# A change to a kernel

A Trainium2 kernel in raw Bass. Each change is traced through the code before it is run; then its result is given, and at the end why.

## The inputs

From the reference program:

~~~python
D_MODEL = 1024
BATCH = 1
SEQ = 256
DEPTH = 2
D_RNN = D_MODEL
N_LRU_BLOCKS = 8
LRU_BLOCK = D_RNN // N_LRU_BLOCKS
CONV_WIDTH = 4
CONV_PAD_LEFT = 1
LRU_C = 8.0
HEAD_DIM = 64
HEADS_PER_GROUP = 4
WINDOWS = (128, 512, 2048)
DILATIONS = (1, 4, 16)
N_GROUPS = len(WINDOWS)
N_ATT_HEADS = N_GROUPS * HEADS_PER_GROUP
ATT_WIDTH = N_ATT_HEADS * HEAD_DIM
ATT_OUT = HEADS_PER_GROUP * HEAD_DIM
ROT_DIM = HEAD_DIM // 4
ROPE_THETA = 500000.0
BAND_BLOCK = 64
N_BRANCHES = 2
IN_WIDTH = 2 * D_RNN + 3 * ATT_WIDTH + N_BRANCHES * D_MODEL
D_FF = 2816
N_EXPERTS = 8
TOP_K = 2
D_EXPERT = 3584
N_DENSE = (DEPTH + 1) // 2
N_MOE = DEPTH // 2
RMS_EPS = 1e-6
kernel_name = "hybrid_rglru_dilated_attn_moe_encoder"
_drawn_inputs = setup_inputs
def setup_inputs(seed: int = 0) -> dict:
    key = jax.random.key(seed)
    ks = jax.random.split(key, 24)
    f32 = jnp.float32
    def nrm(k, shape, fan_in):
        return jax.random.normal(k, shape, f32) * (fan_in ** -0.5)
    u = jax.random.uniform(ks[10], (DEPTH, 2, D_RNN), f32, 0.9, 0.999)
    a0 = u ** (1.0 / LRU_C)
    lru_lambda = jnp.log(a0) - jnp.log1p(-a0)
    return {
        "x": jax.random.normal(ks[0], (BATCH, SEQ, D_MODEL), f32),
        "norm_mix_g": 1.0 + 0.02 * jax.random.normal(ks[1], (DEPTH, D_MODEL), f32),
        "w_in": nrm(ks[2], (DEPTH, D_MODEL, IN_WIDTH), D_MODEL),
        "conv_w": nrm(ks[3], (DEPTH, CONV_WIDTH, D_RNN), CONV_WIDTH),
        "conv_b": 0.02 * jax.random.normal(ks[4], (DEPTH, D_RNN), f32),
        "w_rgate": nrm(ks[5], (DEPTH, 2, N_LRU_BLOCKS, LRU_BLOCK, LRU_BLOCK), LRU_BLOCK),
        "b_rgate": 0.02 * jax.random.normal(ks[6], (DEPTH, 2, D_RNN), f32),
        "w_igate": nrm(ks[7], (DEPTH, 2, N_LRU_BLOCKS, LRU_BLOCK, LRU_BLOCK), LRU_BLOCK),
        "b_igate": 0.02 * jax.random.normal(ks[8], (DEPTH, 2, D_RNN), f32),
        "lru_lambda": lru_lambda,
        "w_proj_lru": nrm(ks[11], (DEPTH, D_RNN, D_MODEL), D_RNN),
        "w_proj_att": nrm(ks[12], (DEPTH, ATT_OUT, D_MODEL), ATT_OUT),
        "w_out": nrm(ks[13], (DEPTH, D_MODEL, D_MODEL), D_MODEL),
        "norm_ffn_g": 1.0 + 0.02 * jax.random.normal(ks[14], (DEPTH, D_MODEL), f32),
        "w_dense_gate": nrm(ks[15], (N_DENSE, D_MODEL, D_FF), D_MODEL),
        "w_dense_up": nrm(ks[16], (N_DENSE, D_MODEL, D_FF), D_MODEL),
        "w_dense_down": nrm(ks[17], (N_DENSE, D_FF, D_MODEL), D_FF),
        "w_router": nrm(ks[18], (N_MOE, D_MODEL, N_EXPERTS), D_MODEL),
        "w_exp_gate": nrm(ks[19], (N_MOE, N_EXPERTS, D_MODEL, D_EXPERT), D_MODEL),
        "w_exp_up": nrm(ks[20], (N_MOE, N_EXPERTS, D_MODEL, D_EXPERT), D_MODEL),
        "w_exp_down": nrm(ks[21], (N_MOE, N_EXPERTS, D_EXPERT, D_MODEL), D_EXPERT),
        "final_norm_g": 1.0 + 0.02 * jax.random.normal(ks[22], (D_MODEL,), f32),
    }
def setup_inputs(seed=0):
    import zlib
    import numpy as np
    out = dict(_drawn_inputs(seed))
    spreads = {}
    factors = {'b_rgate': 3.326, 'b_igate': 2.945, 'final_norm_g': 2.824}
    for name, (base, spread) in spreads.items():
        noise = np.random.default_rng([zlib.crc32(name.encode()), seed]).standard_normal(out[name].shape)
        drawn = base * np.exp(spread * noise) if base else spread * noise
        out[name] = __import__('jax').numpy.asarray(drawn.astype(out[name].dtype))
    for name, factor in factors.items():
        out[name] = (out[name] * factor).astype(out[name].dtype)
    return out
~~~

## The kernel

This version passes the check below. Parts that the changes do not touch are left out, as marked.

~~~python
from contextlib import ExitStack
import numpy as np
import concourse.bass as bass
from concourse import mybir
F32 = mybir.dt.float32
F32R = mybir.dt.float32r
I32 = mybir.dt.int32
ALU = mybir.AluOpType
ACT = mybir.ActivationFunctionType
AX = mybir.AxisListType
P = 128
D = 1024
KT = D // P
T = 256
TB = T // P
DEPTH = 2
CB = 512
HEADS, SLOTS, GROUPS, DH = 12, 4, 3, 64
QK = 2 * HEADS * DH
VW = HEADS * DH
WINDOWS, DILATIONS = (128, 512, 2048), (1, 4, 16)
UNITS = TB * SLOTS
F_DENSE, F_EXP, EXPERTS = 2816, 3584, 8
EPS = 1e-6
SCALE = DH ** -0.5
NEG = -1e30
PART = 2048
HALF = PART // 2
R = 6
H = 4
LAG = 2
MIXER = ([(("x", n), "n", i) for i in range(2) for n in range(2)]
# ... lines 33 to 37 left out
DSTEPS = F_DENSE // CB
ESTEPS = F_EXP // CB
E_PARTS = 6 * ESTEPS
NPASS_TOKENS = P
def dense_order():
    out = []
    for c in range(DSTEPS + 1):
        kind, parts = ("n", 2) if c < DSTEPS else ("h", 1)
        step = [((w, c), kind, i) for w in ("gate", "up") for i in range(parts)]
        out += sorted(step, key=lambda part: part[2]) if c == 0 else step
        if c:
            out += [(("down", c - 1, n), "n", 0) for n in range(2)]
    return out[:-1] + [(("down", DSTEPS, 0), "s", 0)] + out[-1:]
def expert_order():
    out = []
    for c in range(ESTEPS):
        out += [("gate", c), ("up", c)]
        if 0 < c < ESTEPS - 2:
            out += [("down", c - 1)]
    return out + [("down", c) for c in range(ESTEPS - 3, ESTEPS)]
def schedule():
    steps = []
    def norm_half(k, n):
        steps.extend([("xg", k, n), ("sq", k, n)])
# ... lines 62 to 64 left out
    for L in range(DEPTH):
        side = {}
        def at(gap, *what):
            side.setdefault(gap, []).extend(what)
        if L == 0:
            for i in range(3):
                at(1.5 + i / 2, ("rate", i))
        at(3, ("evac", ("x", 0)))
        at(4, ("tx", 0), ("evac", ("x", 1)), ("conv", 0))
        at(5, ("tx", 1), ("lg", 0, 0), ("conv", 1))
        at(6, ("evac", ("qkv", 0)), ("conv", 2), ("lg", 0, 1))
        at(7, ("conv", 3), ("lg", 0, 2))
        at(8, ("evac", ("qkv", 1)), ("lg", 0, 3))
        for (d, hf), (tanh, decay, root, scan) in zip(
                ((0, 0), (0, 1), (1, 0), (1, 1)),
                ((8, 8.5, 9.5, 10), (10.5, 11, 12, 12.5), (13.5, 14, 15, 15.5), (16, 16.5, 17, 17.5))):
            at(tanh, ("la", d, hf))
            at(decay, ("le", d, hf))
            at(root, ("lb", d, hf))
            at(scan, ("ls", d, hf))
        at(10, ("evac", ("qkv", 2)), ("rope",))
        at(12, ("evac", ("qkv", 3)), ("lg", 1, 0))
        at(12.5, ("lg", 1, 1))
        at(13, ("evac", ("qkv", 4)), ("lg", 1, 2))
        at(14.5, ("lg", 1, 3))
        at(15, ("evac", ("y", 0)))
        at(15.5, ("ty", 0))
        at(17, ("evac", ("y", 1)))
        at(17.5, ("ty", 1))
        at(18, ("tq", 0), ("tq", 1))
        at(18.5, ("tq", 2), ("tq", 3))
        at(19, ("tq", 4), ("tq", 5), ("evac", ("g1", 0)))
        for i, gap in enumerate((19.5, 20, 20.5, 21.5, 22, 22.5, 23.5, 24, 24.5, 25.5)):
            stages = [("av", i - 2), ("ap", i - 1), ("as", i)]
            at(gap, *(s for s in stages if 0 <= s[1] < UNITS))
        at(21, ("evac", ("g1", 1)), ("lf", 0))
        at(22, ("lf", 1))
        at(23, ("evac", ("g0", 0)), ("lf", 2))
        at(24, ("lf", 3))
        at(25, ("evac", ("g0", 1)))
        at(26, ("ta",))
# ... lines 106 to 148 left out
STEPS = schedule()
def tables():
# ... lines 151 to 153 left out
    for L in range(DEPTH):
# ... lines 155 to 157 left out
    for j, (key, kind, i, width) in enumerate(todo):
# ... lines 159 to 161 left out
        if key not in kinds:
# ... lines 163 to 168 left out
                    p = ring[width] % width
                    ring[width] += 1
                pair[key].append(p)
                freed[key].append(uses[p])
                uses[p] += TB
    turn, n = {}, 0
    count = {"tn": 2, "tx": 2, "ty": 2, "tq": 1, "ap": 2, "av": 1, "ta": 1, "tm": 2, "th": 2}
    for s in STEPS:
        if s[0] in count:
            turn[s] = n
            n += count[s[0]]
    return half_at, last_half, pair, freed, kinds, turn, n, 2 * len(todo)
HALF_AT, LAST_HALF, PAIR, FREED, KIND, TURN, N_TURN, N_HALF = tables()
STATIC_PARTS = N_HALF // 2
TOTAL_PARTS = STATIC_PARTS + EXPERTS * E_PARTS
assert E_PARTS % R == 0 and (2 * E_PARTS) % H == 0
C_ID, C_IOTA, C_BEFORE, C_ONES = 0, P, 2 * P, 3 * P
C_MASK = 4 * P
C_COS = C_MASK + TB * GROUPS * T
C_SIN = C_COS + TB * 8
C_LOW = C_SIN + TB * 8
C_END = C_LOW + EXPERTS * EXPERTS
V_CONVW = 0
V_CONVB = V_CONVW + DEPTH * 4 * KT
V_BR = V_CONVB + DEPTH * KT
V_BI = V_BR + DEPTH * 2 * KT
V_LAM = V_BI + DEPTH * 2 * KT
V_ROUTER = V_LAM + DEPTH * 2 * KT
V_END = V_ROUTER + KT * EXPERTS
E_AT = {key: 4 * i for i, key in enumerate(expert_order())}
E_HALVES = 2 * E_PARTS
AT_COMBINE = [E_AT["up", 0] + 2 + 4 * i for i in range(4)]
AT_SLOT = E_AT["down", 0] + 6
AT_SELECT = AT_SLOT + 2
AT_HID = [E_AT["up", c + 1] for c in range(ESTEPS - 2)] + [E_AT["down", c] for c in
                                                          range(ESTEPS - 3, ESTEPS - 1)]
AT_GATHER = [E_AT["down", ESTEPS - 2] + 2 + j for j in range(2)]
E_USE = {what: n for n, (_, what) in enumerate(sorted(
    [(h, ("combine", i)) for i, h in enumerate(AT_COMBINE)] + [(AT_SLOT, ("slot", 0))]
    + [(h, ("hid", c)) for c, h in enumerate(AT_HID)] + [(h, ("gather", j)) for j, h in enumerate(AT_GATHER)]))}
E_TURNS = len(E_USE)
assert E_TURNS % 2 == 0
def build(nc, stream, gates_w, x_in, norms, consts_in, vecs_in, out):
    with ExitStack() as ctx:
        def keep(name, shape, dt=F32, into=ctx):
            return into.enter_context(nc.sbuf_tensor(name, shape, dt))
        def sem(name):
            return ctx.enter_context(nc.semaphore(name))
# ... lines 217 to 222 left out
        xn = keep("xn", [P, TB, D])
# ... lines 224 to 226 left out
        NC = DEPTH * 2 * KT
        rate = keep("rate", [P, 3, NC])
        small = keep("small", [P, 64])
        with ExitStack() as m:
            wg = keep("wg", [P, 2, 2, KT, P], into=m)
        with ExitStack() as m:
            sm = keep("sm", [P, 2, GROUPS * T], into=m)
            pt = keep("pt", [P, 2 * GROUPS, P], into=m)
            att = keep("att", [P, TB, T], into=m)
            att_hi = keep("att_hi", [P, 2, T], F32R, m)
            att_lo = keep("att_lo", [P, 2, T], F32R, m)
        keep("wg_place", [P, 4 * KT * P])
        arena = ExitStack()
        with arena:
            qk = keep("qk", [P, TB, QK], into=arena)
            v = keep("v", [P, TB, VW], into=arena)
# ... lines 243 to 283 left out
            share = keep("share", [P, TB, EXPERTS + 2], into=m)
            most = keep("most", [P, 2], into=m)
            most_i = keep("most_i", [P, 2], I32, m)
        bank = [ctx.enter_context(nc.psum_tensor(f"bank{i}", [P, CB], F32)) for i in range(4)]
        mid = ctx.enter_context(nc.psum_tensor("mid", [P, 2, CB], F32))
        turn = [ctx.enter_context(nc.psum_tensor(f"turn{i}", [P, CB], F32)) for i in range(2)]
        def acc(p, b):
            return mid[:, b, :] if p == 2 else bank[2 * p + b][:, :]
        ident = const[:, C_ID:C_ID + P]
        iota = const[:, C_IOTA:C_IOTA + P]
        before = const[:, C_BEFORE:C_BEFORE + P]
        ones = const[:, C_ONES:C_ONES + P]
        band = const[:, C_MASK:C_COS].rearrange("p (b k) -> p b k", b=TB)
# ... lines 297 to 305 left out
        ms, sd, rstd = (small[:, 2 * i:2 * i + 2] for i in range(3))
        mx, nm, rs, rr = (small[:, 8 + 2 * i:10 + 2 * i] for i in range(4))
# ... lines 308 to 319 left out
        turned = sem("turned")
        turn_hi = sem("turn_hi")
        turn_free = [sem(f"turn_free{i}") for i in range(2)]
# ... lines 323 to 340 left out
        gelu_ready = sem("gelu_ready")
        lru_full = sem("lru_full")
        lru_hi_ready = sem("lru_hi_ready")
        lru_ready = sem("lru_ready")
        nm_ready = sem("neg_max_ready")
        p_ready = sem("probs_ready")
        merged = sem("merged")
        silu_ready = sem("silu_ready")
        xn_hi_ready = sem("xn_hi_ready")
        xn_lo_ready = sem("xn_lo_ready")
        rw_ready = sem("router_weights_ready")
        logit_full = sem("logits_full")
        logit_rows = sem("logit_rows")
# ... lines 354 to 369 left out
        def product_done(eng, key):
            eng.wait_ge(used, LAST_HALF[key])
        def bank_full(eng, idx):
            eng.wait_ge(turned, idx + 1)
        def bank_read(eng, idx):
            eng.wait_ge(turn_free[idx % 2], idx // 2 + 1)
        def split_hi(act, h, e=0):
            part = h // 2
            if h % 2 == 0:
                act.wait_ge(landed[part % R], 16 * (part // R + 1) + e * (16 * E_PARTS // R))
            if h >= H:
                act.wait_ge(used, h - H + 1 + e * 2 * E_PARTS)
            lo = (h % 2) * HALF
            nc.scalar.activation(w_hi[:, h % H, :], raw[:, part % R, lo:lo + HALF],
                                 ACT.Copy).then_inc(hi_ready, 1)
        def split_lo(dve, h, e=0):
            part = h // 2
            lo = (h % 2) * HALF
            dve.wait_ge(hi_ready, h + 1 + e * 2 * E_PARTS)
            nc.vector.tensor_tensor(w_lo[:, h % H, :], raw[:, part % R, lo:lo + HALF],
                                    w_hi[:, h % H, :].bitcast(F32), ALU.subtract).then_inc(lo_ready, 1)
        def mm3(out_, s_hi, s_lo, wh, wl, start, stop):
            nc.tensor.matmul(out_, s_hi, wh, start=start, stop=False)
            nc.tensor.matmul(out_, s_hi, wl, start=False, stop=False)
            return nc.tensor.matmul(out_, s_lo, wh, start=False, stop=stop)
        def half_of(key, part):
            return HALF_AT[key, part]
        def scans_done(L, d, hf):
            return (L * 2 + d) * KT + 4 * (hf + 1)
        def evac_value(key, n=0):
            return FREED[key][n] + TB
        def evacuated(eng, key, n=0):
            eng.wait_ge(pair_free[PAIR[key][n]], evac_value(key, n))
        def mid_before(L, use):
            lru = min(use, 8)
            at_ = use - lru
            return L * 16 + use, L * (8 * 4 + 8) + 4 * lru + at_
        def xslice(n):
            return slice(n * CB, (n + 1) * CB)
        def x_done(eng, k, n, b):
            L = (k - 1) // 2
            if k == 0:
                eng.wait_ge(s_x[n], 16)
                return
            if k % 2:
                key = (L, ("out", n))
            else:
                key = (L, ("down", DSTEPS, 0) if n == 0 else ("down", DSTEPS - 1, 1))
            eng.wait_ge(pair_free[PAIR[key][0]], FREED[key][0] + b + 1)
# ... lines 419 to 422 left out
        def _(sp):
            def load(slot_, part, group):
                sp.dma_start(raw[:, slot_, :], stream[part, :, :]).then_inc(landed[slot_], 16)
            def load_x(n):
                sp.dma_start(x[:, :, xslice(n)], x_in.rearrange("(b p) d -> p b d", p=P)[:, :, xslice(n)]
                             ).then_inc(s_x[n], 16)
# ... lines 429 to 438 left out
            for part in range(TOTAL_PARTS // R * R, TOTAL_PARTS + 1):
                sp.wait_ge(lo_ready, 2 * (part - R + 1))
                load(part % R, part, 0)
            sp.wait_ge(route_ready, 1)
# ... lines 443 to 455 left out
        def _(pool):
            def load_gain(k):
                pool.dma_start(gain[:, :], norms[k:k + 1, :].to_broadcast([P, D])).then_inc(s_gain, 16)
# ... lines 459 to 461 left out
            for s in STEPS:
# ... lines 463 to 475 left out
                elif s[0] == "rope":
                    L = s[1]
# ... lines 478 to 482 left out
                    NH = QK // DH
# ... lines 484 to 487 left out
                    W = TB * NH * 8
# ... lines 489 to 497 left out
        def _(act):
# ... lines 499 to 501 left out
            def turn_high(dst, src, idx):
                bank_full(act, idx)
                nc.scalar.activation(dst, src, ACT.Copy).then_inc(turn_hi, 1)
                hi[0] += 1
            ahead = [0]
            def split_half():
                split_hi(act, ahead[0])
                ahead[0] += 1
            def square(k, n, b, place):
                if n == 0 and b == 0 and k:
                    act.wait_ge(ms_ready, k)
                nc.scalar.activation(place, x[:, b, xslice(n)], ACT.Square,
                                     accum_out=ss[:, n, b:b + 1]).then_inc(sq_sum, 1)
            def deviation(k):
                act.wait_ge(ms_ready, k + 1)
                nc.scalar.activation(sd, ms, ACT.Sqrt).then_inc(sd_ready, 1)
            for s in STEPS:
# ... lines 519 to 542 left out
                elif kind == "evac":
# ... lines 544 to 547 left out
                    if what in ("x", "y", "qkv"):
# ... lines 549 to 558 left out
                        nc.scalar.activation(dst, acc(p, 0)[:, 0:w], ACT.Copy,
                                             scale=rstd[:, 0:1]).then_inc(pair_free[p], 1)
                    elif what in ("g0", "g1"):
                        product_done(act, key)
# ... lines 563 to 567 left out
                        for b in range(TB):
                            dst = qk[:, b, xslice(n)] if what == "g1" else sg0[:, b, xslice(n)]
                            nc.scalar.activation(dst, acc(p, b), ACT.Sigmoid,
                                                 scale=rstd[:, b:b + 1]).then_inc(pair_free[p], 1)
                    elif what == "gate":
                        product_done(act, key)
# ... lines 574 to 581 left out
                elif kind == "ty":
                    _, L, c = s
                    for k in range(2):
# ... lines 585 to 587 left out
                        nc.scalar.activation(gy[:, n:n + 2, :],
                                             turn[idx % 2][:, :].rearrange("p (n t) -> p n t", n=2),
                                             ACT.Gelu_apprx_tanh).then_inc(turn_free[idx % 2], 1)
                elif kind == "lg":
                    _, L, d, pr = s
# ... lines 593 to 600 left out
                elif kind == "la":
# ... lines 602 to 605 left out
                    else:
                        act.wait_ge(scanned, 4 * k)
                    act.wait_ge(mid_free, mid_before(L, d * 4 + 2 * hf + 1)[1] + 4)
                    for q in range(4):
                        n = 4 * hf + q
# ... lines 611 to 624 left out
                elif kind == "lb":
                    nc.scalar.activation(root[:, :, :], root[:, :, :], ACT.Sqrt).then_inc(sq_ready, 1)
                elif kind == "lf":
                    _, L, pr = s
# ... lines 629 to 631 left out
                elif kind == "tq" and s[2] % 2 == 0:
                    idx = TURN[s]
                    bank_full(act, idx)
                    act.wait_ge(scanned, scans_done(s[1], 1, 1))
                    nc.scalar.activation(qkT[:, s[2], :, :],
                                         turn[idx % 2][:, :].rearrange("p (a t) -> p a t", a=2),
                                         ACT.Copy).then_inc(turn_free[idx % 2], 1)
                elif kind == "as":
                    _, L, u = s
                    k = 8 * L + u
                    act.wait_ge(nm_ready, k + 1)
                    nc.scalar.activation(sm[:, u % 2, :], sm[:, u % 2, :], ACT.Exp,
                                         bias=nm[:, u % 2:u % 2 + 1], scale=SCALE,
                                         accum_out=rs[:, u % 2:u % 2 + 1]).then_inc(p_ready, 1)
                elif kind == "ap":
                    idx = TURN[s]
                    bank_full(act, idx)
                    nc.scalar.activation(pt[:, 0:4, :],
                                         turn[idx % 2][:, :].rearrange("p (a t) -> p a t", a=4),
                                         ACT.Copy).then_inc(turn_free[idx % 2], 1)
                elif kind == "ta":
                    turn_high(att_hi[:, :, :],
                              turn[TURN[s] % 2][:, :].rearrange("p (a t) -> p a t", a=2), TURN[s])
                elif kind == "tm":
# ... lines 656 to 670 left out
            for b in range(TB):
                nc.scalar.activation(xn_hi[:, b, :], xn[:, b, :], ACT.Copy,
                                     scale=rstd[:, b:b + 1]).then_inc(xn_hi_ready, 1)
            act.wait_ge(top_ready, 1)
            nc.scalar.activation(lg[:, :, :], lg[:, :, :], ACT.Exp).then_inc(share_exp, 1)
            def experts(pas):
                t0 = T0 + pas * (2 + EXPERTS * E_TURNS + 4)
                h0 = H0 + pas * EXPERTS * E_HALVES
                def full(idx, e):
                    act.wait_ge(turned, idx + 1 + e * E_TURNS)
                def gather_hi(first, j, e):
                    full(first + j, e)
                    nc.scalar.activation(g_hi[:, 4 * j:4 * j + 4, :],
                                         turn[(first + j) % 2][:, :].rearrange("p (k t) -> p k t", k=4),
                                         ACT.Copy).then_inc(g_hi_ready, 1)
                def output_hi(n, e):
                    act.wait_ge(used, h0 + e * E_HALVES)
                    nc.scalar.activation(y_hi[:, xslice(n)], mid[:, n, :], ACT.Copy).then_inc(y_hi_ready, 1)
                for j in range(2):
                    gather_hi(t0, j, 0)
# ... lines 691 to 724 left out
        def _(pe):
            def turn_bank(idx):
                if idx >= 2:
                    pe.wait_ge(turn_free[idx % 2], idx // 2)
                return turn[idx % 2]
            def gemm(key, part, hh, s_hi, s_lo):
# ... lines 731 to 735 left out
                if part == 0 and hh == 0:
                    for n in range(width):
                        if FREED[key][n]:
                            pe.wait_ge(pair_free[PAIR[key][n]], FREED[key][n])
                    if key[1] == ("lru", 0):
                        pe.wait_ge(mid_free, mid_before(key[0], 8 + UNITS)[1])
                h = half_of(key, part) + hh
                pe.wait_ge(lo_ready, h + 1)
                for k in range(kts):
                    kt = k if kind == "s" else (part * 2 + hh) * kts + k
                    for n in range(width) if kind != "s" else (hh,):
                        o = k * cols if kind == "s" else (k * width + n) * cols
                        wh = w_hi[:, h % H, o:o + cols]
# ... lines 749 to 756 left out
            for s in STEPS:
                kind = s[0]
                if kind == "tn":
                    _, k, j = s
                    for b in range(TB):
# ... lines 762 to 764 left out
                        for q in range(4):
                            kt = 4 * j + q
                            ins = nc.tensor.transpose(t_[:, q * P:(q + 1) * P],
                                                      xn[:, b, kt * P:(kt + 1) * P], ident)
                        ins.then_inc(turned, 1)
                    a_from[j] = TURN[s]
                elif kind == "G":
# ... lines 772 to 790 left out
                elif kind in ("tx", "ty"):
                    _, L, c = s
                    evacuated(pe, (L, ("x" if kind == "tx" else "y", c)))
                    for k in range(2):
                        idx = TURN[s] + k
                        t_ = turn_bank(idx)
                        for q in range(2):
                            n = 4 * c + 2 * k + q
                            for b in range(TB):
                                ins = nc.tensor.transpose(t_[:, q * T + b * P:q * T + (b + 1) * P],
                                                          xn[:, b, n * P:(n + 1) * P], ident)
                        ins.then_inc(turned, 1)
                elif kind == "lg":
                    _, L, d, pr = s
# ... lines 805 to 815 left out
                elif kind == "tq":
# ... lines 817 to 820 left out
                    for a in range(2):
                        for b in range(TB):
                            o = a * (QK // 2) + j * P
                            ins = nc.tensor.transpose(t_[:, a * T + b * P:a * T + (b + 1) * P],
                                                      qk[:, b, o:o + P], ident)
                    ins.then_inc(turned, 1)
                elif kind == "as":
                    _, L, u = s
# ... lines 829 to 836 left out
                        head = g * SLOTS + sl
                        o = DH * (head % 2)
                        ins = nc.tensor.matmul(flat[:, g * T:(g + 1) * T],
                                               qkT[o:o + DH, head // 2, 0, b * P:(b + 1) * P],
                                               qkT[o:o + DH, head // 2, 1, :], start=True, stop=True)
                    ins.then_inc(mid_full, 1)
                elif kind == "ap":
                    _, L, u = s
                    pe.wait_ge(p_ready, 8 * L + u + 1)
                    for i, n in enumerate((4, 2)):
                        idx = TURN[s] + i
                        t_ = turn_bank(idx)
                        for k in range(n):
                            o = (4 * i + k) * P
                            ins = nc.tensor.transpose(t_[:, k * P:(k + 1) * P], sm[:, u % 2, o:o + P], ident)
                        ins.then_inc(turned, 1)
                elif kind == "av":
                    _, L, u = s
                    b, sl = u // SLOTS, u % SLOTS
                    for i in range(2):
                        bank_read(pe, TURN[("ap", L, u)] + i)
                    idx = TURN[s]
                    t_ = turn_bank(idx)
                    for i in range(2 * GROUPS):
                        g, kb = i // 2, i % 2
                        o = (g * SLOTS + sl) * DH
                        ins = nc.tensor.matmul(t_[:, 0:DH], pt[:, i, :], v[:, kb, o:o + DH],
                                               start=i == 0, stop=i == 2 * GROUPS - 1)
                    ins.then_inc(turned, 1)
                elif kind == "ta":
                    _, L = s
                    for u in range(6, 8):
                        bank_read(pe, TURN[("av", L, u)])
                    idx = TURN[s]
                    t_ = turn_bank(idx)
                    for a in range(2):
                        for b in range(TB):
                            ins = nc.tensor.transpose(t_[:, a * T + b * P:a * T + (b + 1) * P],
                                                      att[:, b, a * P:(a + 1) * P], ident)
                    ins.then_inc(turned, 1)
                elif kind == "tm":
                    _, L, j = s
                    pe.wait_ge(merged, 2 * L + j + 1)
                    for b in range(TB):
                        idx = TURN[s] + b
                        t_ = turn_bank(idx)
                        for k in range(4):
                            kt = 4 * j + k
                            ins = nc.tensor.transpose(t_[:, k * P:(k + 1) * P],
                                                      qk[:, b, kt * P:(kt + 1) * P], ident)
                        ins.then_inc(turned, 1)
                    a_from[j] = TURN[s]
                elif kind == "th":
# ... lines 890 to 892 left out
                    for b in range(TB):
                        idx = TURN[s] + b
                        t_ = turn_bank(idx)
                        for k in range(w):
                            ins = nc.tensor.transpose(t_[:, k * P:(k + 1) * P],
                                                      hid[c % 2][:, b, k * P:(k + 1) * P], ident)
                        ins.then_inc(turned, 1)
            pe.wait_ge(rw_ready, 2)
            for kt in range(KT):
# ... lines 902 to 920 left out
            def wait_turn(idx, e):
                pe.wait_ge(turn_free[idx % 2], idx // 2 + e * (E_TURNS // 2))
                return turn[idx % 2]
            def read_out(idx, e):
                pe.wait_ge(turn_free[idx % 2], idx // 2 + 1 + e * (E_TURNS // 2))
            def gather(idx, j, e):
                t_ = wait_turn(idx + j, e)
                for k in range(4):
                    kt = 4 * j + k
                    for i, (src, b) in enumerate([(s_, b) for b in range(TB) for s_ in (xn_hi, xn_lo)]):
                        ins = nc.tensor.matmul(t_[:, k * P:(k + 1) * P], src[:, b, kt * P:(kt + 1) * P],
                                               sel[:, b, :], start=i == 0, stop=i == 2 * TB - 1)
                ins.then_inc(turned, 1)
            def combine(idx, i, e):
                b, n = i // 2, i % 2
                t_ = wait_turn(idx, e)
                nc.tensor.matmul(t_[:, :], selT[:, b * P:(b + 1) * P], y_hi[:, xslice(n)],
                                 start=True, stop=False)
                nc.tensor.matmul(t_[:, :], selT[:, b * P:(b + 1) * P], y_lo[:, xslice(n)],
                                 start=False, stop=True).then_inc(turned, 1)
            def experts(pas):
                g0 = pas * (EXPERTS + 1)
# ... lines 943 to 949 left out
                with pe.Fori(0, EXPERTS) as e:
                    for i in range(E_HALVES):
# ... lines 952 to 956 left out
                        if i == AT_SLOT:
                            t_ = wait_turn(tl + E_USE["slot", 0], e)
                            for b in range(TB):
                                ins = nc.tensor.transpose(t_[:, b * P:(b + 1) * P],
                                                          sel[:, b, :].bitcast(F32), ident)
                            ins.then_inc(turned, 1)
                        for c in range(ESTEPS):
                            if i == AT_HID[c]:
                                t_ = wait_turn(tl + E_USE["hid", c], e)
                                pe.wait_ge(e_hid, s0 + c + 1 + e * ESTEPS)
                                for k in range(4):
# ... lines 968 to 1005 left out
        def _(dve):
            links = [0]
            hi = [0]
            def link(ins):
                ins.then_inc(chain, 1)
                links[0] += 1
                dve.wait_ge(chain, links[0])
            def turn_low(dst, dst_hi, src, idx):
                hi[0] += 1
                dve.wait_ge(turn_hi, hi[0])
                nc.vector.tensor_tensor(dst, src, dst_hi.bitcast(F32),
                                        ALU.subtract).then_inc(turn_free[idx % 2], 1)
            def inverse_deviation(k):
                dve.wait_ge(sq_sum, 4 * (k + 1))
                link(nc.vector.tensor_tensor(ms, ss[:, 0, :], ss[:, 1, :], ALU.add))
                nc.vector.tensor_scalar(ms, ms, 1.0 / D, EPS, ALU.mult, ALU.add).then_inc(ms_ready, 1)
                dve.wait_ge(sd_ready, k + 1)
                nc.vector.reciprocal(rstd, sd).then_inc(rstd_ready, 1)
                dve.wait_ge(rstd_ready, k + 1)
            def rates(stage):
                r0, r1, r2 = rate[:, 0, :], rate[:, 1, :], rate[:, 2, :]
                TERMS = 9
# ... lines 1028 to 1051 left out
            def split_half():
                split_lo(dve, ahead[0])
                ahead[0] += 1
            last_sum = {}
            for s in STEPS:
# ... lines 1057 to 1145 left out
                elif kind == "tx":
                    _, L, c = s
                    for k in range(2):
# ... lines 1149 to 1151 left out
                        nc.vector.tensor_copy(xT[:, n:n + 2, 1:T + 1],
                                              turn[idx % 2][:, :].rearrange("p (n t) -> p n t", n=2)
                                              ).then_inc(turn_free[idx % 2], 1)
                elif kind == "conv":
                    _, L, pr = s
# ... lines 1157 to 1186 left out
                elif kind == "router":
                    dve.wait_ge(rw_ready, 1)
                    nc.vector.tensor_tensor(rw[:, 1, :], router, rw[:, 0, :].bitcast(F32),
                                            ALU.subtract).then_inc(rw_ready, 1)
                elif kind == "ls":
                    _, L, d, hf = s
# ... lines 1193 to 1207 left out
                elif kind == "lf":
# ... lines 1209 to 1216 left out
                    nc.vector.tensor_tensor(lru_lo[:, 2 * pr:2 * pr + 2, :], y2,
                                            lru_hi[:, 2 * pr:2 * pr + 2, :].bitcast(F32),
                                            ALU.subtract).then_inc(lru_ready, 1)
                elif kind == "tq" and s[2] % 2 == 1:
                    idx = TURN[s]
                    bank_full(dve, idx)
                    dve.wait_ge(scanned, scans_done(s[1], 1, 1))
                    nc.vector.tensor_copy(qkT[:, s[2], :, :],
                                          turn[idx % 2][:, :].rearrange("p (a t) -> p a t", a=2)
                                          ).then_inc(turn_free[idx % 2], 1)
                elif kind == "as":
                    _, L, u = s
                    b = u // SLOTS
                    uses, frees = mid_before(L, 8 + u)
                    dve.wait_ge(mid_full, uses + 1)
                    if u >= 2:
                        bank_full(dve, TURN[("ap", L, u - 2)] + 1)
                        bank_read(dve, TURN[("av", L, u - 2)])
                    flat = mid[:, :, :].rearrange("p a c -> p (a c)")
                    nc.vector.tensor_tensor_reduce(out=sm[:, u % 2, :], in0=flat[:, 0:GROUPS * T],
                                                   in1=band[:, b, :], scale=1.0, scalar=NEG, op0=ALU.add,
                                                   op1=ALU.max,
                                                   accum_out=mx[:, u % 2:u % 2 + 1]).then_inc(mid_free, 1)
                    dve.wait_ge(mid_free, frees + 1)
                    nc.vector.tensor_scalar(nm[:, u % 2:u % 2 + 1], mx[:, u % 2:u % 2 + 1], -SCALE, None,
                                            ALU.mult).then_inc(nm_ready, 1)
                elif kind == "ap":
                    _, L, u = s
                    idx = TURN[s] + 1
                    bank_full(dve, idx)
                    nc.vector.tensor_copy(pt[:, 4:6, :],
                                          turn[idx % 2][:, 0:2 * P].rearrange("p (a t) -> p a t", a=2)
                                          ).then_inc(turn_free[idx % 2], 1)
                    dve.wait_ge(p_ready, 8 * L + u + 1)
                    link(nc.vector.reciprocal(rr[:, u % 2:u % 2 + 1], rs[:, u % 2:u % 2 + 1]))
                elif kind == "av":
                    _, L, u = s
                    b, sl = u // SLOTS, u % SLOTS
                    idx = TURN[s]
                    bank_full(dve, idx)
                    nc.vector.tensor_scalar(att[:, b, sl * DH:(sl + 1) * DH], turn[idx % 2][:, 0:DH],
                                            rr[:, u % 2:u % 2 + 1], None,
                                            ALU.mult).then_inc(turn_free[idx % 2], 1)
                elif kind == "ta":
                    turn_low(att_lo[:, :, :], att_hi[:, :, :],
                             turn[TURN[s] % 2][:, :].rearrange("p (a t) -> p a t", a=2), TURN[s])
                elif kind == "tm":
                    j = s[2]
                    for b in range(TB):
# ... lines 1266 to 1271 left out
                    w = 4 if c < DSTEPS else 2
                    for b in range(TB):
                        idx = TURN[s] + b
                        r_ = (slice(None), slice(0, w), slice(b * P, (b + 1) * P))
                        turn_low(hT_lo[c % 2][r_], hT_hi[c % 2][r_],
                                 turn[idx % 2][:, 0:w * P].rearrange("p (k t) -> p k t", k=w), idx)
            for b in range(TB):
                dve.wait_ge(xn_hi_ready, b + 1)
                nc.vector.scalar_tensor_tensor(out=xn_lo[:, b, :], in0=xn[:, b, :], scalar=rstd[:, b:b + 1],
                                               in1=xn_hi[:, b, :].bitcast(F32), op0=ALU.mult,
                                               op1=ALU.subtract).then_inc(xn_lo_ready, 1)
            nc.vector.memset(y_hi[:, :].bitcast(F32), 0.0).then_inc(chain, 1)
            nc.vector.memset(y_lo[:, :].bitcast(F32), 0.0).then_inc(chain, 1)
            nc.vector.memset(selT[:, :].bitcast(F32), 0.0).then_inc(chain, 1)
            nc.vector.memset(slot[:, :, :], -1.0).then_inc(chain, 1)
            links[0] += 4
            dve.wait_ge(chain, links[0])
            nc.vector.memset(share[:, :, :], 0.0).then_inc(y_ready, 2)
            dve.wait_ge(y_ready, 2)
            dve.wait_ge(logit_full, 1)
            nc.vector.tensor_copy(lgT[:, :], mid[0:EXPERTS, 0, 0:T]).then_inc(logit_rows, 1)
            dve.wait_ge(logit_full, 2)
            for b in range(TB):
                nc.vector.tensor_scalar(lg[:, b, :], mid[:, 1, b * EXPERTS:(b + 1) * EXPERTS],
                                        rstd[:, b:b + 1], None, ALU.mult).then_inc(chain, 1)
            links[0] += TB
            dve.wait_ge(chain, links[0])
# ... lines 1299 to 1310 left out
            link(nc.vector.tensor_reduce(mask[:, :, :], cmp_[:, :, :, :], AX.X, ALU.add))
            nc.vector.tensor_scalar(mask[:, :, :], mask[:, :, :], 1.5, None, ALU.is_lt).then_inc(mask_ready, 1)
            for b in range(TB):
                ins = nc.vector.tensor_scalar(lg[:, b, :], lg[:, b, :], top[:, b, 0:1], None, ALU.subtract)
                ins.then_inc(chain, 1) if b == 0 else ins.then_inc(top_ready, 1)
            links[0] += 1
            dve.wait_ge(mask_ready, 1)
            dve.wait_ge(rank_full, 1)
            ranks = slot[:, :, 1:EXPERTS + 1]
            link(nc.vector.tensor_scalar(ranks, mid[:, :, 0:EXPERTS], 1.0, None, ALU.add))
            link(nc.vector.tensor_tensor(ranks, ranks, mask[:, :, :], ALU.mult))
            link(nc.vector.tensor_scalar(ranks, ranks, -1.0, None, ALU.add))
            def select(col):
                for b in range(TB):
                    nc.vector.tensor_scalar(sel[:, b, :], iota, slot[:, b, col], None,
                                            ALU.is_equal).then_inc(sel_ready, 1)
            for b in range(TB):
                dve.wait_ge(xn_lo_ready, b + 1)
            select(slice(1, 2))
            link(nc.vector.tensor_reduce(most[:, 0:1], bank[0][:, 0:EXPERTS], AX.X, ALU.max))
# ... lines 1331 to 1338 left out
            def experts(pas):
# ... lines 1340 to 1343 left out
                def gather_lo(first, j, n):
                    dve.wait_ge(g_hi_ready, n)
                    nc.vector.tensor_tensor(g_lo[:, 4 * j:4 * j + 4, :],
                                            turn[(first + j) % 2][:, :].rearrange("p (k t) -> p k t", k=4),
                                            g_hi[:, 4 * j:4 * j + 4, :].bitcast(F32),
                                            ALU.subtract).then_inc(turn_free[(first + j) % 2], 1)
                def output_lo(n, e):
                    dve.wait_ge(y_hi_ready, 2 * g0 + n + 1 + e * 2)
                    nc.vector.tensor_tensor(y_lo[:, xslice(n)], mid[:, n, :], y_hi[:, xslice(n)].bitcast(F32),
                                            ALU.subtract).then_inc(y_ready, 1)
                def add_output(idx, i, e, col):
                    b, n = i // 2, i % 2
                    dve.wait_ge(turned, idx + 1 + e * E_TURNS)
                    xs = x[:, b, xslice(n)]
                    nc.vector.scalar_tensor_tensor(out=xs, in0=turn[idx % 2][:, :], scalar=share[:, b, col],
                                                   in1=xs, op0=ALU.mult,
                                                   op1=ALU.add).then_inc(turn_free[idx % 2], 1)
                if pas:
                    select(slice(1, 2))
# ... lines 1363 to 1365 left out
                with dve.Fori(0, EXPERTS) as e:
                    for i in range(E_HALVES):
# ... lines 1368 to 1374 left out
                        if i == AT_SLOT:
                            idx = tl + E_USE["slot", 0]
                            dve.wait_ge(turned, idx + 1 + e * E_TURNS)
                            nc.vector.tensor_copy(selT[:, :], turn[idx % 2][:, 0:T]
                                                  ).then_inc(turn_free[idx % 2], 1)
                        if i == AT_SELECT:
                            select(bass.ds(e + 2, 1))
                        for c in range(ESTEPS):
# ... lines 1383 to 1387 left out
                            if i == AT_HID[c]:
                                idx = tl + E_USE["hid", c]
                                dve.wait_ge(eT_hi_ready, s0 + c + 1 + e * ESTEPS)
                                nc.vector.tensor_tensor(eT_lo[c % 2][:, :, :],
                                                        turn[idx % 2][:, :].rearrange("p (k t) -> p k t", k=4),
                                                        eT_hi[c % 2][:, :, :].bitcast(F32),
                                                        ALU.subtract).then_inc(turn_free[idx % 2], 1)
                        for j in range(2):
                            if i == AT_GATHER[j]:
# ... lines 1397 to 1418 left out
def pack_cols(w, kt, cols):
    return w.reshape(kt, P, cols).transpose(1, 0, 2)
def part_of(w, kind, i):
    if kind == "s":
        return pack_cols(w, 2, D).reshape(P, 2, 2, CB).transpose(0, 2, 1, 3).reshape(P, PART)
    kt = {"n": 4, "h": 8, "w": 2}[kind]
    return pack_cols(w[i * kt * P:(i + 1) * kt * P], kt, w.shape[1]).reshape(P, PART)
# ... lines 1426 to 1428 left out
    def put(*part):
        nonlocal n
        out[n] = part_of(*part)
        n += 1
    g0 = 2 * D + 3 * VW
    for L in range(DEPTH):
        w_in = inp["w_in"][L]
        for (what, i), kind, part in MIXER:
# ... lines 1437 to 1496 left out
def by_channel(a):
    a = a.reshape(a.shape[:-1] + (a.shape[-1] // P, P))
    return np.moveaxis(a, -1, 0).reshape(P, -1)
def kernel(**inputs):
# ... lines 1501 to 1516 left out
    aps = [nc.dram_tensor(f"in_{k}", a.shape, mybir.dt.from_np(a.dtype), kind="ExternalInput").ap()
           for k, a in arrays.items()]
    out = nc.dram_tensor("out_x", (T, D), F32, kind="ExternalOutput").ap()
# ... lines 1520 to 1523 left out
~~~

## The check

Each version is built for the chip and then run in the instruction-level simulator with its race detector on. The run must end, and the outputs must be finite and agree with the reference within bounds. A version can fail by a data race, a semaphore race, a deadlock, NaN or inf, wrong values, a read of memory that it has not written, or a refusal by the build. The simulator fills memory that was never written with NaN and refuses most reads of bytes that still belong to an earlier tile.

## Change 1, to the kernel above

~~~diff
--- before.py
+++ after.py
@@ -75,13 +75,6 @@
         at(6, ("evac", ("qkv", 0)), ("conv", 2), ("lg", 0, 1))
         at(7, ("conv", 3), ("lg", 0, 2))
         at(8, ("evac", ("qkv", 1)), ("lg", 0, 3))
-        for (d, hf), (tanh, decay, root, scan) in zip(
-                ((0, 0), (0, 1), (1, 0), (1, 1)),
-                ((8, 8.5, 9.5, 10), (10.5, 11, 12, 12.5), (13.5, 14, 15, 15.5), (16, 16.5, 17, 17.5))):
-            at(tanh, ("la", d, hf))
-            at(decay, ("le", d, hf))
-            at(root, ("lb", d, hf))
-            at(scan, ("ls", d, hf))
         at(10, ("evac", ("qkv", 2)), ("rope",))
         at(12, ("evac", ("qkv", 3)), ("lg", 1, 0))
         at(12.5, ("lg", 1, 1))
@@ -91,12 +84,19 @@
         at(15.5, ("ty", 0))
         at(17, ("evac", ("y", 1)))
         at(17.5, ("ty", 1))
+        for (d, hf), (tanh, decay, root, scan) in zip(
+                ((0, 0), (0, 1), (1, 0), (1, 1)),
+                ((8, 8.5, 9.5, 10), (10.5, 11, 12, 12.5), (13.5, 14, 15, 15.5), (16, 16.5, 17, 17.5))):
+            at(tanh, ("la", d, hf))
+            at(decay, ("le", d, hf))
+            at(root, ("lb", d, hf))
+            at(scan, ("ls", d, hf))
         at(18, ("tq", 0), ("tq", 1))
         at(18.5, ("tq", 2), ("tq", 3))
         at(19, ("tq", 4), ("tq", 5), ("evac", ("g1", 0)))
-        for i, gap in enumerate((19.5, 20, 20.5, 21.5, 22, 22.5, 23.5, 24, 24.5, 25.5)):
-            stages = [("av", i - 2), ("ap", i - 1), ("as", i)]
-            at(gap, *(s for s in stages if 0 <= s[1] < UNITS))
+        for i in range(UNITS + 3):
+            stages = [("av", i - 3), ("ap", i - 2), ("as", i)]
+            at(19.5 + i / 2, *(s for s in stages if 0 <= s[1] < UNITS))
         at(21, ("evac", ("g1", 1)), ("lf", 0))
         at(22, ("lf", 1))
         at(23, ("evac", ("g0", 0)), ("lf", 2))
@@ -172,7 +172,7 @@
                 freed[key].append(uses[p])
                 uses[p] += TB
     turn, n = {}, 0
-    count = {"tn": 2, "tx": 2, "ty": 2, "tq": 1, "ap": 2, "av": 1, "ta": 1, "tm": 2, "th": 2}
+    count = {"tn": 2, "tx": 2, "ty": 2, "tq": 1, "ap": 2, "ta": 1, "tm": 2, "th": 2}
     for s in STEPS:
         if s[0] in count:
             turn[s] = n
@@ -287,6 +287,8 @@
         bank = [ctx.enter_context(nc.psum_tensor(f"bank{i}", [P, CB], F32)) for i in range(4)]
         mid = ctx.enter_context(nc.psum_tensor("mid", [P, 2, CB], F32))
         turn = [ctx.enter_context(nc.psum_tensor(f"turn{i}", [P, CB], F32)) for i in range(2)]
+        def unit_out(u):
+            return mid[:, 1, GROUPS * T - CB + DH * (u % 4):GROUPS * T - CB + DH * (u % 4 + 1)]
         def acc(p, b):
             return mid[:, b, :] if p == 2 else bank[2 * p + b][:, :]
         ident = const[:, C_ID:C_ID + P]
@@ -344,6 +346,8 @@
         lru_ready = sem("lru_ready")
         nm_ready = sem("neg_max_ready")
         p_ready = sem("probs_ready")
+        out_full = sem("unit_output_full")
+        out_read = sem("unit_output_read")
         merged = sem("merged")
         silu_ready = sem("silu_ready")
         xn_hi_ready = sem("xn_hi_ready")
@@ -739,6 +743,7 @@
                             pe.wait_ge(pair_free[PAIR[key][n]], FREED[key][n])
                     if key[1] == ("lru", 0):
                         pe.wait_ge(mid_free, mid_before(key[0], 8 + UNITS)[1])
+                        pe.wait_ge(out_read, UNITS * (key[0] + 1))
                 h = half_of(key, part) + hh
                 pe.wait_ge(lo_ready, h + 1)
                 for k in range(kts):
@@ -855,18 +860,17 @@
                     b, sl = u // SLOTS, u % SLOTS
                     for i in range(2):
                         bank_read(pe, TURN[("ap", L, u)] + i)
-                    idx = TURN[s]
-                    t_ = turn_bank(idx)
+                    if u >= 4:
+                        pe.wait_ge(out_read, UNITS * L + u - 3)
                     for i in range(2 * GROUPS):
                         g, kb = i // 2, i % 2
                         o = (g * SLOTS + sl) * DH
-                        ins = nc.tensor.matmul(t_[:, 0:DH], pt[:, i, :], v[:, kb, o:o + DH],
+                        ins = nc.tensor.matmul(unit_out(u), pt[:, i, :], v[:, kb, o:o + DH],
                                                start=i == 0, stop=i == 2 * GROUPS - 1)
-                    ins.then_inc(turned, 1)
+                    ins.then_inc(out_full, 1)
                 elif kind == "ta":
                     _, L = s
-                    for u in range(6, 8):
-                        bank_read(pe, TURN[("av", L, u)])
+                    pe.wait_ge(out_read, UNITS * (L + 1))
                     idx = TURN[s]
                     t_ = turn_bank(idx)
                     for a in range(2):
@@ -1231,7 +1235,6 @@
                     dve.wait_ge(mid_full, uses + 1)
                     if u >= 2:
                         bank_full(dve, TURN[("ap", L, u - 2)] + 1)
-                        bank_read(dve, TURN[("av", L, u - 2)])
                     flat = mid[:, :, :].rearrange("p a c -> p (a c)")
                     nc.vector.tensor_tensor_reduce(out=sm[:, u % 2, :], in0=flat[:, 0:GROUPS * T],
                                                    in1=band[:, b, :], scale=1.0, scalar=NEG, op0=ALU.add,
@@ -1252,11 +1255,9 @@
                 elif kind == "av":
                     _, L, u = s
                     b, sl = u // SLOTS, u % SLOTS
-                    idx = TURN[s]
-                    bank_full(dve, idx)
-                    nc.vector.tensor_scalar(att[:, b, sl * DH:(sl + 1) * DH], turn[idx % 2][:, 0:DH],
-                                            rr[:, u % 2:u % 2 + 1], None,
-                                            ALU.mult).then_inc(turn_free[idx % 2], 1)
+                    dve.wait_ge(out_full, UNITS * L + u + 1)
+                    nc.vector.tensor_scalar(att[:, b, sl * DH:(sl + 1) * DH], unit_out(u),
+                                            rr[:, u % 2:u % 2 + 1], None, ALU.mult).then_inc(out_read, 1)
                 elif kind == "ta":
                     turn_low(att_lo[:, :, :], att_hi[:, :, :],
                              turn[TURN[s] % 2][:, :].rearrange("p (a t) -> p a t", a=2), TURN[s])
@@ -1275,11 +1276,6 @@
                         r_ = (slice(None), slice(0, w), slice(b * P, (b + 1) * P))
                         turn_low(hT_lo[c % 2][r_], hT_hi[c % 2][r_],
                                  turn[idx % 2][:, 0:w * P].rearrange("p (k t) -> p k t", k=w), idx)
-            for b in range(TB):
-                dve.wait_ge(xn_hi_ready, b + 1)
-                nc.vector.scalar_tensor_tensor(out=xn_lo[:, b, :], in0=xn[:, b, :], scalar=rstd[:, b:b + 1],
-                                               in1=xn_hi[:, b, :].bitcast(F32), op0=ALU.mult,
-                                               op1=ALU.subtract).then_inc(xn_lo_ready, 1)
             nc.vector.memset(y_hi[:, :].bitcast(F32), 0.0).then_inc(chain, 1)
             nc.vector.memset(y_lo[:, :].bitcast(F32), 0.0).then_inc(chain, 1)
             nc.vector.memset(selT[:, :].bitcast(F32), 0.0).then_inc(chain, 1)
@@ -1315,6 +1311,11 @@
                 ins.then_inc(chain, 1) if b == 0 else ins.then_inc(top_ready, 1)
             links[0] += 1
             dve.wait_ge(mask_ready, 1)
+            for b in range(TB):
+                dve.wait_ge(xn_hi_ready, b + 1)
+                nc.vector.scalar_tensor_tensor(out=xn_lo[:, b, :], in0=xn[:, b, :], scalar=rstd[:, b:b + 1],
+                                               in1=xn_hi[:, b, :].bitcast(F32), op0=ALU.mult,
+                                               op1=ALU.subtract).then_inc(xn_lo_ready, 1)
             dve.wait_ge(rank_full, 1)
             ranks = slot[:, :, 1:EXPERTS + 1]
             link(nc.vector.tensor_scalar(ranks, mid[:, :, 0:EXPERTS], 1.0, None, ALU.add))
~~~

### Trace

1. The hunks in order.
- schedule: the `la/le/lb/ls` loop moves below the `ty` entries, with the same gaps but a later place within each gap that it shares with the entries it passed.
- schedule: attention units now step every half gap from 19.5, with `("av", i - 3), ("ap", i - 2), ("as", i)` for i = 0..10.
- tables: `av` leaves `count`, so turn indices drop by 8 per layer.
- `unit_out(u)`: a 64-column slice of `mid[:, 1, ...]`.
- New semaphores `out_full` and `out_read`.
- gemm: an extra `out_read` wait before `("lru", 0)`.
- PE `av`: writes `unit_out(u)`, waits `out_read` for u >= 4, increments `out_full`.
- PE `ta`: waits `out_read`.
- DVE `as`: loses `bank_read(av u-2)`.
- DVE `av`: reads `unit_out(u)`, increments `out_read`.
- The `xn_lo` loop moves behind `dve.wait_ge(mask_ready, 1)`.

2. Loop move. Do gaps now hold a step before something it needs? At 12.5 `lg 1,1` precedes `ls 0,1`. Pair 1 covers channels 2 and 3, which belong to half 0, scanned at gap 10. At 10 `ls 0,0` follows `rope`; at 15.5 and 17.5 `ls` follows `ty`, whose printed ACT output is `gy`. No printed wait becomes circular; some `lg` and `ls` lines are left out.

3. Turn counts. The removal takes 8 indices per layer, 16 in all, so later parities stay. Each `ap` uses two consecutive indices: ACT frees the first and DVE the second, once each. `turn_bank` waits `idx // 2` on that parity, which is the number of earlier uses. Counts agree.

4. `pt` and `sm` reuse. At gap i PE runs av(i-3), then ap(i-2). The copies of ap(i-2) into `pt` wait for `turned` from transposes issued after av(i-3). The Trainium skill states that matmuls complete in program order, so av(i-3) has finished with `pt`. `as` for u writes `sm[:, u % 2]` only after `bank_full(... ("ap", L, u - 2) + 1)`, the last transpose reading that slot. Both are ordered.

5. `rr` and `rs`. For u = 2, DVE ap(2) at trip 4 writes `rr` column 0, read by av(0) at trip 3. Between them as(3) on DVE waits its own `mid_free`, an increment behind av(0) on a strict FIFO engine. `rs` column 0 is rewritten by ACT as(2) after `nm_ready`, which follows the linked reciprocal of ap(0). Ordered without the removed wait.

6. `unit_out` addresses. `GROUPS * T - CB` is 768 - 512 = 256, so u = 0 uses columns 256..319 of `mid` bank 1 and u = 3 uses 448..511; u = 4 returns to 256. Scores use flat columns 0..767: bank 0 whole, and columns 0..255 of bank 1. Bytes are disjoint and the operands legal: PE writes fp32 PSUM, DVE reads one PSUM tensor and a scalar column. Slot reuse: u = 4 in layer 0 waits `out_read` 1, u = 7 waits 4; in layer 1 u = 4 waits 9. Each is the read of unit u-4.

7. Does `start=True` hurt a neighbour? It clears written-bits over the whole of bank 1, not data. The six matmuls of a unit run contiguously on PE, and the `as` matmuls are single groups, so no open sum loses its bits. That part is sound.

8. Bank 1 now serves two streams, and the Trainium skill says the hazard unit is bank × quadrant, even for disjoint columns. Is a PE write of `unit_out` ordered against the DVE read of scores? Take trip 3. PE av(0) waits `bank_read` of ap(0), both indices, and for u < 4 nothing else. On DVE, ap(0) was at trip 2, and `stages` puts as(2) after it. So `turn_free` for ap(0) is raised before DVE begins as(2), whose `tensor_tensor_reduce` reads `flat[:, 0:768]`, including bank 1. PE as(2) has already raised `mid_full`. PE may then write columns 256..319 of bank 1 while DVE reads columns 0..255 of it.

9. Could a later wait close that? PE's next wait on `mid_free` would belong to as(3), but that comes after av(0) in the list. PE ap(1) waits `p_ready` after av(0) too. For u = 4 at trip 7, `out_read` 1 comes from DVE av(0) at trip 3, well before as(6). Gemm halves between trips wait `lo_ready`, but where DVE splits that half relative to as(2) is left out. The splits run ahead of use (`ahead`, H = 4, `LAG = 2`), so they need not follow it. No printed line closes the pair.

10. The opposite pair: DVE reads `unit_out` while PE writes new scores. At trip 3 PE issues av(0), ap(1), as(3). DVE av(0) waits `out_full` 1 and reads bank 1. The `mid_free` value that frees the scores is that of as(2), raised before DVE reaches av(0). PE ap(1) waits `p_ready` and turn banks freed by ap(0), neither following DVE av(0). No printed wait links as(3) to `out_read` of unit 0; the first lines of PE `as` are left out, but the diff does not touch them and `out_read` is new. So the group-2 matmul may write bank 1 columns 0..255 during that DVE read. The pattern repeats up to as(7) against av(4).

11. In the former version units ended in `turn` banks freed by `turn_free`, so PE and DVE never met in one bank this way. The new semaphores guard slots by address only.

12. Ends of the phase. `("lru", 0)` waits `out_read` 8 in layer 0 and 16 in layer 1 before reusing `mid`. `ta` waits the same counts before reading `att`. Both are complete.

13. `xn_lo` move. ACT writes `xn_hi` before its `top_ready` wait, so `xn_hi_ready` arrives. DVE still waits `xn_lo_ready` before `select`. Printed logits are scaled by `rstd` after the product, which suits unscaled operands; the PE logit lines are left out. No cycle is visible.

14. Weighing: slots, values and turn counts hold. Steps 8 and 10 leave TensorE and VectorE in `mid` bank 1 on all quadrants with no order. Values could still come out right where timing separates them, and detection depends on bank-level checking. The forecast is a PSUM bank conflict, first around trip 3 of layer 0.

Verdict before the run: it fails with a data race (chance of passing: 24 in 100).

### Result

The version failed with a data race.

~~~text
PsumBankConflict: PSUM bank conflict (core 0): DVE READ(mid) and the earlier PE WRITE(mid) both use PSUM bank 5, partitions 0-31, and nothing orders them: the earlier instruction is PE instruction #653 and engine DVE is only synchronized with PE instructions through #635.
Prior Instruction I-3568 :  PE Matmult out=[dt.float32@mid_set+768:[[1024, 128], [1, 64]]] in=[dt.float32@v_set+1280:[[1536, 128], [1, 64]], dt.float32@pt_set+640:[[768, 128], [1, 128]]] start_tensor_calc=False stop_tensor_calc=True tile_size=(128, 128) tile_position=(0, 0)  update:S[unit_output_full]++1
Current Instruction I-8996 : DVE TENSOR_TENSOR_REDUCE_ADD_MAX wait:S[turned]>=20 out=[dt.float32@sm_set:[[1536, 128], [1, 768]], dt.float32@small_set+8:[[64, 128], [1, 1]]] in=[dt.float32@mid_set:[[1024, 128], [1, 768]], dt.float32@const_set+512:[[2144, 128], [1, 768]], -1000000000000000000000000000000, 1] isa_opcode=174 verify=True op_name=TENSOR_TENSOR_REDUCE_ADD_MAX rd1_en=True subdim=0 shape=CustomDveShape.TTSS imm2=0.0 row=1 perf_max=0 stateful=False 
~~~

## Trying a fix

Step 8 found this fault. `turned>=20` is DVE `as` of unit 2, after ap(0)'s turn indices 18 and 19. PE #653, the earlier write, is av(0)'s sixth matmul at column 768; DVE's view of PE stops at #635. Both use bank 5. A repair that keeps `unit_out` in `mid` bank 1 must order both directions, step 10's pair too.

~~~diff
--- before.py
+++ after.py
@@ -832,4 +832,6 @@
                 elif kind == "as":
                     _, L, u = s
+                    if u >= 3:
+                        pe.wait_ge(out_read, UNITS * L + u - 2)
                     b, sl = u // SLOTS, u % SLOTS
                     uses, frees = mid_before(L, 8 + u)
@@ -861,6 +863,7 @@
                     for i in range(2):
                         bank_read(pe, TURN[("ap", L, u)] + i)
-                    if u >= 4:
-                        pe.wait_ge(out_read, UNITS * L + u - 3)
+                    pe.wait_ge(mid_free, mid_before(L, 8 + min(u + 3, UNITS))[1])
+                    if u:
+                        pe.wait_ge(out_read, UNITS * L + u)
                     for i in range(2 * GROUPS):
                         g, kb = i // 2, i % 2
~~~

PE `av` now follows the score read of unit u+2, or 7 at the tail, and the output read of unit u-1. PE `as` follows the output read of unit u-3. Every awaited DVE step stands no later in `STEPS` than its waiter and needs only PE work already issued, so no cycle is seen. The moved `xn_lo` loop, past which the first failure never ran, is the main risk, with left-out lines around it. A pass is more likely than not. Chance of passing: 79 in 100.

The patched version passed the check.

The pass confirms the order on `mid` bank 1; the patched version was not run on a chip. The patch cures the fault and keeps the new schedule and `unit_out`. Given up is the four-slot overlap: `av` of unit u now waits for the output read of unit u-1. The turn indices 18 and 19 rest partly on left-out `tn` steps, and the forecast that no cycle arises rested partly on other left-out lines. No hunk was tested alone.

## Why change 1 failed

The deciding rule is the message's bank check. The Trainium skill's PSUM page agrees that disjoint columns of one bank and quadrant collide, raising PSUM_COLLISION and mostly corrupting a colliding read, so a chip is at risk whenever the two overlap in time. Before the change `av` wrote `turn` banks released by `turn_free`, and `mid` held scores alone in this phase.

The trace in hindsight. The forecast was right. Step 8 decided it, and its pair is the one reported. One detail in it is too strong: only VectorE's release of ap(0)'s second turn index must come before as(2) on VectorE. ScalarE's release of the first index may come later, and the pair stays unordered either way.

Step 9's doubt, whether left-out half splits order the pair, is settled for this pair: nothing orders it. Steps 2, 9, 10 and 13 rest partly on left-out lines. Step 10's reverse pair was not run to a report; the patched version orders it with a wait on `out_read` before the scores of units 3 to 7. The moved `xn_lo` loop ran in the patched version and passed with it.

To carry over. When a result moves into spare columns of a PSUM bank that another stream uses, check that any two accesses of that bank and quadrant by different engines, reads included, are ordered, because semaphores that guard the columns alone do not order the bank.
